# A change to a kernel

A Trainium2 kernel in Tile. Each change is traced through the code before it is run; then its result is given, and at the end why.

## The inputs

From the reference program:

~~~python
D_MODEL = 1024
BATCH = 1
SEQ = 1024
DEPTH = 2
F32 = jnp.float32
GDN_HEADS = 6
GDN_DK = 64
GDN_DV = 64
GDN_CONV = 5
GDN_CHUNK = 64
GDN_QK_W = GDN_HEADS * GDN_DK
GDN_W = GDN_HEADS * GDN_DV
GDN_QKV_W = 2 * GDN_QK_W + GDN_W
MLA_HEADS = 6
MLA_NOPE = 64
MLA_ROPE = 32
MLA_V = 64
MLA_Q_RANK = 192
MLA_KV_RANK = 128
MLA_QBLOCK = 128
ROPE_THETA = 10000.0
MLA_W = MLA_HEADS * MLA_V
RWKV_HEADS = 4
RWKV_HD = 64
RWKV_DECAY_LORA = 64
RWKV_ICLR_LORA = 64
RWKV_W = RWKV_HEADS * RWKV_HD
RWKV_SHIFT_W = 3 * RWKV_W + RWKV_DECAY_LORA + RWKV_ICLR_LORA
RWKV_LN_EPS = 64e-5
D_MIX = GDN_W + MLA_W + RWKV_W
NORM_EPS = 1e-6
N_IN = sum(width for _, width in IN_LAYOUT)
DEPTH_2 = 1
N_META = 16
D_CONV = D_MODEL
CONV_WIDTH = 31
HG_HEADS = 8
HG_DK = 128
HG_DV = D_MODEL // HG_HEADS
D_HK = HG_HEADS * HG_DK
D_HV = HG_HEADS * HG_DV
CHUNK = 64
EPS = 1e-6
SPLIT_SIZES = (D_CONV, D_CONV, D_CONV, D_HK, D_HK, D_HV, D_HV, D_MODEL, D_MODEL)
_first_inputs = second_inputs
def setup_inputs(seed=0):
    out = dict(first_inputs(seed))
    for name, value in second_inputs(seed + 1).items():
        if name != "x":
            out[name + "_2"] = value
    return out
def setup_inputs(seed=0):
    import zlib
    import numpy as np
    out = dict(_drawn_inputs(seed))
    spreads = {}
    factors = {'gdn_norm_g': 3.007,
     'mla_q_norm_g': 8.0,
     'mla_kv_norm_g': 8.0,
     'rwkv_k_k': 3.812,
     'rwkv_k_a': 3.398,
     'rwkv_ln_g': 4.195,
     'rwkv_ln_b': 3.82}
    for name, (base, spread) in spreads.items():
        noise = np.random.default_rng([zlib.crc32(name.encode()), seed]).standard_normal(out[name].shape)
        drawn = base * np.exp(spread * noise) if base else spread * noise
        out[name] = jnp.asarray(drawn.astype(out[name].dtype))
    for name, factor in factors.items():
        out[name] = (out[name] * factor).astype(out[name].dtype)
    return out
~~~

## The kernel

This version passes the check below. Parts that the changes do not touch are left out, as marked.

~~~python
# ... lines 1 to 3 stand in the diff
import concourse.bacc as bacc
import concourse.bass as bass
import concourse.tile as tile
from concourse import mybir
from concourse._compat import with_exitstack
from concourse.bass_utils import run_bass_kernel_spmd
F32 = mybir.dt.float32
F32R = mybir.dt.float32r
I32 = mybir.dt.int32
AF = mybir.ActivationFunctionType
ALU = mybir.AluOpType
AX = mybir.AxisListType
# ... lines 16 to 22 stand in the diff
HALVES = [slice(0, 512), slice(512, 1024)]
def constants():
    cols, at = [], {}
    def put(name, a):
        a = np.asarray(a, np.float32)
        if a.shape[0] < 128:
            a = np.concatenate([a, np.zeros((128 - a.shape[0], a.shape[1]), np.float32)])
        at[name] = (sum(c.shape[1] for c in cols), a.shape[1])
        cols.append(a)
    i64 = np.arange(64)
    le = (i64[:, None] <= i64[None, :]).astype(np.float32)
    gt = (i64[:, None] > i64[None, :]).astype(np.float32)
    z = np.zeros((64, 64), np.float32)
    put("ident", np.eye(128))
    put("eye2", np.concatenate([np.eye(64)] * 2))
    put("bones", np.kron(np.eye(2), np.ones((64, 64))))
    put("ones", np.ones((128, 128)))
    put("eps6s", np.full((128, 128), 1e-6))
    put("trif", np.block([[le, z], [z, le.T]]))
    put("mseg", np.block([[gt, z], [z, gt.T]]))
    put("tri", np.concatenate([le, le.T]))
    lt = gt.T
    part = np.zeros((128, 2))
    part[64:76, 0] = 1
    part[76:88, 1] = 1
    put("rowsel", part)
    put("eps6", np.full((128, 1), 1e-6))
    put("lnq", np.full((128, 1), math.log(0.125)))
    put("zero", np.zeros((128, 1)))
    put("one", np.ones((128, 1)))
    put("eps12", np.full((128, 1), 1e-12))
    put("epsr", np.full((128, 1), 64e-5))
    inv = (np.float32(10000.0) ** (-np.arange(16, dtype=np.float32) / np.float32(16))).astype(np.float32)
    fr = np.zeros((128, 2), np.float32)
    fr[64:80, 0] = fr[80:96, 0] = inv
    fr[64:80, 1], fr[80:96, 1] = -1, 1
    put("freq", fr)
    put("rwf", np.block([[le, lt], [le, lt]]))
    put("rwb", np.block([[le.T, gt], [le.T, gt]]))
    s_, t_ = np.arange(32)[:, None], np.arange(32)[None, :]
    fm = [np.eye(32)]
    for lv in (1, 2, 4, 8, 16):
        fm.append(((s_ // (2 * lv)) == (t_ // (2 * lv))) & ((s_ // lv) % 2 == 0) & ((t_ // lv) % 2 == 1))
    put("fine", np.tile(np.concatenate([m.astype(np.float32) for m in fm], 1), (4, 1)))
    return np.ascontiguousarray(np.concatenate(cols, 1)), at
CONST, CAT = constants()
def reset_mask(k, pool, n, first, step, dt=mybir.dt.bfloat16, tag="rm"):
    m = pool.tile([128, n], dt, tag=tag, name=k.name("rm"))
    k.nc.gpsimd.memset(m, 1.0)
    k.nc.gpsimd.memset(m[:, 0:1], 0.0)
    k.nc.gpsimd.memset(m[:, first::step], 0.0)
    return m
class K:
    def __init__(self, tc, ctx):
        self.tc, self.nc, self.ctx = tc, tc.nc, ctx
        self.n, self.csts = 0, {}
    def pool(self, name, bufs=1, **kw):
        return self.ctx.enter_context(self.tc.tile_pool(name=name, bufs=bufs, **kw))
    def c(self, name):
        a, n = CAT[name]
        t, first = self.csts["rw" if name in ("rwf", "rwb") else name if name == "fine" else ""]
        return t[:, a - first : a - first + n]
    def constants(self, pool, part, first, last):
        a, b = CAT[first][0], sum(CAT[last])
        t = pool.tile([128, b - a], F32, name=self.name("cst"))
        self.nc.sync.dma_start(t, self.cst_d[:, a:b])
        self.csts[part] = (t, a)
    def psum(self, ex, **banks):
        return [
            ex.enter_context(self.tc.tile_pool(name=self.name(nm), bufs=b, space=PSUM, reuse_waits="tile"))
            for nm, b in banks.items()
        ]
    def name(self, s):
        self.n += 1
        return f"{s}_{self.n}"
def b3(ap, n):
    return ap.unsqueeze(2).broadcast_to([ap.shape[0], ap.shape[1], n])
def rsqrt_to(k, out, src, bias_eps, bias_ln="zero", scale=1.0):
    nc = k.nc
    nc.scalar.activation(out, src, AF.Ln, bias=k.c(bias_eps), scale=scale)
    nc.scalar.activation(out, out, AF.Exp, bias=k.c(bias_ln), scale=-0.5)
def gdn_prep(k, misc, prm, eg_dram):
# ... lines 105 to 126 left out
    ps = k.ps.tile([128, 512], F32, tag="mm", name=k.name("ps"))
# ... lines 128 to 144 left out
    for i, m in enumerate(("trif", "mseg", "bones")):
# ... lines 146 to 158 left out
def gdn_front(k, hp, raw, prm, decays, eg_dram):
# ... lines 160 to 175 left out
        for sl in HALVES:
# ... lines 177 to 182 left out
    yield
# ... lines 184 to 193 left out
    def transposed(x, name):
        out = halves_of(g, n(name))
        for b in range(2):
# ... lines 197 to 201 left out
            for d, h in enumerate(dh):
# ... lines 203 to 218 left out
        ps = k.ps.tile([128, 512], F32, tag="mm", name=n("ps"))
        nc.tensor.matmul(ps, lhsT=k.c("mseg"), rhs=gt.rearrange("p n i -> p (n i)"), start=True, stop=True)
# ... lines 221 to 223 left out
    yield
    am = g.tile([128, 32, CH], F32, tag="b8", name=n("am"))
    for b in range(2):
# ... lines 227 to 230 left out
        for z in range(2):
            ps = k.ps.tile([128, 2, 4, CH], F32, tag="mm", name=n("ps"))
            for w, x in enumerate((kv, qv)):
# ... lines 234 to 237 left out
            for w in range(2):
                for a in range(2):
                    for d, (pv, av) in enumerate(blocks):
# ... lines 241 to 243 left out
    yield
# ... lines 245 to 259 left out
    yield
# ... lines 261 to 274 left out
        ps = k.ps.tile([128, 512], F32, tag="mm", name=n("ps"))
# ... lines 276 to 282 left out
        ps = k.ps.tile([128, 512], F32, tag="mm", name=n("ps"))
# ... lines 284 to 310 left out
    yield dict(u=vt, wt=gk, kd=kd, pt=pt, qg=q2, ge=ge)
def gdn_scan(k, hp, F, prm, y_out):
# ... lines 313 to 318 left out
        ps = k.pso.tile([128, 512], F32, tag="o", name=n("pso"))
# ... lines 320 to 331 left out
    for s in range(NST):
        after = (s + 1) % NST
# ... lines 334 to 353 left out
        if s in (9, 11):
            y.append(g.tile([128, 512], F32, tag="fx", name=n("y")))
# ... lines 356 to 360 left out
    for x in y:
        sq = g.tile([128, T + 4] if tag == "pad" else [128, 512], F32, tag=tag, name=n("sq"))[:, :512]
        nc.scalar.activation(sq, x, AF.Square)
        ps = k.pss.tile([128, 512], F32, tag="sc", name=n("ps"))
        nc.tensor.matmul(ps, lhsT=k.c("bones"), rhs=sq, start=True, stop=True)
        nc.scalar.activation(sq, ps, AF.Ln, bias=k.c("eps6"), scale=1.0 / 64)
        sqs.append(sq)
    for sl, x, sq in zip(HALVES, y, sqs):
# ... lines 369 to 415 left out
    for sl in HALVES:
# ... lines 417 to 421 left out
    for ps, sl in zip(pss, HALVES):
        nc.tensor.matmul(ps, lhsT=k.c("bones"), rhs=sq[:, sl], start=True, stop=True)
    for ps, sl in zip(pss, HALVES):
# ... lines 425 to 438 left out
def rwkv_early(k, gi, d, F, prm, P, w2a2, E):
# ... lines 440 to 453 left out
    for sl in HALVES:
        pss = [k.rx.tile([128, 512], F32, tag="mm", name=n("ps")) for _ in range(2)]
        for ps, h in zip(pss, (slice(0, 64), slice(64, 128))):
# ... lines 457 to 459 left out
        yield
# ... lines 461 to 471 left out
    for sl in HALVES:
# ... lines 473 to 489 left out
        for sl in HALVES:
# ... lines 491 to 499 left out
    for b in range(4):
        pss = [k.rx.tile([128, 512], F32, tag="mm", name=n("ps")) for _ in range(2)]
        for j in range(4):
            c = b * 4 + j
            for z, ps in enumerate(pss):
                h = slice(z * 64, z * 64 + 64)
                nc.tensor.matmul(ps[:, j * 128 : j * 128 + 128], lhsT=kbf[h, c], rhs=rkf[h, c], start=True, stop=True)
        for z, ps in enumerate(pss):
# ... lines 508 to 511 left out
            yield
# ... lines 513 to 520 left out
def rwkv_late(k, d, v_, E):
# ... lines 522 to 531 left out
    for b in range(4):
        ps = psum()
# ... lines 534 to 541 left out
        yield
    for b in range(4):
        cs = slice(b * 4, b * 4 + 4)
        ps = psum()
# ... lines 546 to 548 left out
        ps = psum()
# ... lines 550 to 552 left out
        yield
# ... lines 554 to 565 left out
    for b in range(2):
        ns = slice(b * 16, b * 16 + 16)
        ps = psum()
# ... lines 569 to 574 left out
        ps = psum()
# ... lines 576 to 581 left out
        yield
    for b in range(2):
        bs = slice(b * 8, b * 8 + 8)
        for z in range(2):
# ... lines 586 to 599 left out
            yield
        for what in range(3):
# ... lines 602 to 614 left out
            yield
def rwkv_scan(k, d, E, ys):
# ... lines 617 to 620 left out
    for s in range(1, NST - 1):
        ps = k.rx.tile([128, 512], F32, tag="mm", name=n("psg"))
# ... lines 623 to 625 left out
        yield
    for b in range(2):
        ps = k.rx.tile([128, 512], F32, tag="mm", name=n("psy"))
        last = 6 if d == 1 and b == 1 else 7
        for own in (True, False):
            for j in range(8):
                c = b * 8 + j
                s = c if d == 0 else 15 - c
                for i, z in enumerate(zr):
# ... lines 635 to 637 left out
                    elif s:
# ... lines 639 to 644 left out
        yield
# ... lines 646 to 656 left out
    for ps, sl in zip(pss, HALVES):
        nc.tensor.matmul(ps, lhsT=k.c("bones"), rhs=ys[:, sl], start=True, stop=True)
    sq = g.tile([128, T + 2], F32, tag="t4", name=n("sq"))[:, :T]
    for ps, sl in zip(pss, HALVES):
# ... lines 661 to 663 left out
    for sl in HALVES:
# ... lines 665 to 702 left out
def mla(k, pool, raw, prm, wuq, wukv, cs_d, y_out):
# ... lines 704 to 716 left out
    for sl in HALVES:
# ... lines 718 to 720 left out
    for sl in HALVES:
# ... lines 722 to 725 left out
        ps = k.mS.tile([128, 512], F32, tag="S", name=n("ps"))
        yield nc.tensor.matmul(ps, lhsT=k.c("ones"), rhs=s0, start=True, stop=False)
        yield nc.tensor.matmul(ps, lhsT=k.c("ones")[lo], rhs=s1[lo], start=False, stop=True)
# ... lines 729 to 733 left out
        ps = k.mS.tile([128, 512], F32, tag="S", name=n("ps"))
        yield nc.tensor.matmul(ps, lhsT=k.c("ones"), rhs=s0, start=True, stop=True)
        rsqrt_to(k, s0, ps, "eps6", scale=1.0 / 128)
        nc.vector.scalar_tensor_tensor(ckv[:, sl], ckv[:, sl], prm("kvng"), s0, op0=ALU.mult, op1=ALU.mult)
    for hp in range(3):
# ... lines 739 to 746 left out
        for b in range(2):
            ps = k.mT.tile([128, 512], F32, tag="T", name=n("ps"))
            for j in range(4):
                t = b * 4 + j
                yield nc.tensor.matmul(ps[:, j * 128 : j * 128 + 128], lhsT=ckv[:, t * 128 : t * 128 + 128], rhs=wv, start=True, stop=True)
# ... lines 752 to 757 left out
        def values(z, tp, p):
# ... lines 759 to 762 left out
            for b in range(4):
                ps = k.mT.tile([128, 512], F32, tag="T", name=n("ps"))
                for j in range(2):
                    kt = b * 2 + j
                    for i in range(2):
                        c = j * 256 + i * 128
                        yield nc.tensor.transpose(ps[:, c : c + 128], p[i][kt // 4][:, (kt % 4) * 128 : (kt % 4) * 128 + 128], k.c("ident"))
# ... lines 770 to 772 left out
                for j in range(2):
# ... lines 774 to 776 left out
                    for i, (o, l, r) in enumerate(two[::-1] if kt == 7 else two):
                        yield nc.tensor.matmul(o, lhsT=l, rhs=r[:, c], start=kt + i == 0, stop=kt + i == 8)
# ... lines 779 to 782 left out
        def queries(z, hf):
            sl = HALVES[hf]
            ps = k.mS.tile([128, 512], F32, tag="S", name=n("ps"))
            yield nc.tensor.matmul(ps[0:96], lhsT=wa[:, z * 96 : z * 96 + 96], rhs=cq0[:, sl], start=True, stop=False)
            yield nc.tensor.matmul(ps[0:96], lhsT=wb[:, z * 96 : z * 96 + 96], rhs=mc[lo, sl], start=False, stop=True)
# ... lines 788 to 790 left out
        before = ()
        yield from queries(0, 0)
        for z in range(2):
            for sl in HALVES:
                ps = k.mS.tile([128, 512], F32, tag="S", name=n("ps"))
                yield nc.tensor.matmul(ps[lo], lhsT=wk[:, z * 128 : z * 128 + 64], rhs=ckv[:, sl], start=True, stop=True)
                nc.scalar.activation(kh[lo, sl], ps[lo], AF.Copy)
                nc.vector.tensor_tensor(kl[lo, sl], ps[lo], kh[lo, sl].bitcast(F32), op=ALU.subtract)
            sums = g.tile([128, 8, 2], F32, tag="sums", name=n("sums"))
            for hf, sl in enumerate(HALVES):
                for tp in range(2):
                    if tp == 1 and z + hf < 2:
                        yield from queries(z + hf, 1 - hf)
                    pp = []
                    for i in range(2):
                        t = hf * 4 + tp * 2 + i
                        ts = slice(t * 128, t * 128 + 128)
                        pss = [k.mS.tile([128, 512], F32, tag="S", name=n("pss")) for _ in range(2)]
                        m = g.tile([128, 3], F32, tag="m", name=n("m"))
                        for h, ks in enumerate(HALVES):
                            for c, (qx, kx) in enumerate(((qh, kh), (qh, kl), (ql, kh))):
                                yield nc.tensor.matmul(pss[h], lhsT=qx[:, ts], rhs=kx[:, ks], start=c == 0, stop=c == 2)
                            nc.vector.reduce_max(m[:, h : h + 1], pss[h], axis=AX.X)
                        nc.vector.tensor_scalar(m[:, 2:3], m[:, 0:1], m[:, 1:2], -SCALE, op0=ALU.max, op1=ALU.mult)
                        p = [g.tile([128, 512], F32, tag="p", name=n("p")) for _ in range(2)]
                        for h in range(2):
                            nc.scalar.activation(p[h], pss[h], AF.Exp, bias=m[:, 2:3], scale=SCALE, accum_out=sums[:, t, h : h + 1])
                        pp.append(p)
                    yield from before
                    before = values(z, hf * 2 + tp, pp)
            nc.vector.tensor_tensor(rs[:, :, z], sums[:, :, 0], sums[:, :, 1], op=ALU.add)
        yield from before
        nc.vector.reciprocal(rs, rs)
        for b, sl in enumerate(HALVES):
            rr = g.tile([128, 4, 2, 64], F32, tag="p", name=n("rr"))
            nc.gpsimd.tensor_copy(rr, rs[:, b * 4 : b * 4 + 4].unsqueeze(3).broadcast_to([128, 4, 2, 64]))
            ps = k.mT.tile([128, 512], F32, tag="T", name=n("ps"))
            for j in range(4):
                yield nc.tensor.transpose(ps[:, j * 128 : j * 128 + 128], rr[:, j].rearrange("p h e -> p (h e)"), k.c("ident"))
            nc.vector.tensor_tensor(y[:, sl], y[:, sl], ps, op=ALU.mult)
        nc.sync.dma_start(y_out[hp], y)
def split_hi_lo(k, hi, lo, src, hi_eng="act", lo_eng="pool"):
    nc = k.nc
    if hi_eng == "act":
        first = nc.scalar.activation(hi, src, AF.Copy)
    else:
        first = getattr(nc, hi_eng).tensor_copy(hi, src)
    e = nc.gpsimd if lo_eng == "pool" else nc.vector
    e.tensor_tensor(lo, src, hi.bitcast(F32), op=ALU.subtract)
    return first
class Weight:
    def __init__(self, k, wsrc):
        self.k, self.src, self.parts, self.at = k, wsrc, [], {}
    def load(self, c):
        self.raw = self.k.wp.tile([128, 4, 128], F32, tag="wr", name=self.k.name("wr"))
        self.k.nc.sync.dma_start(self.raw, self.src[:, c * 4 : c * 4 + 4])
    def split(self, after=None):
        k = self.k
        p = [k.wp.tile([128, 4, 128], F32R, tag=t, name=k.name(t)) for t in ("wh", "wl")]
        first = split_hi_lo(k, *p, self.raw)
        if after is not None:
            k.tc.add_manual_dep(first.ins, after.ins.name, SYNC, reason="after the load")
        self.parts.append(p)
    def __call__(self, a):
        return lambda i: self.parts[i // 4][a][:, i % 4]
SYNC = mybir.DependencyInfo(mybir.DependencyClass.Sync, mybir.DependencyReason.DATA)
def product(k, ps, w, x, sl):
    nc = k.nc
    for i in range(8):
        for a, b in ((0, 0), (0, 1), (1, 0)):
            yield nc.tensor.matmul(ps, lhsT=w(a)(i), rhs=x[b](i)[:, sl], start=i == 0 and a == b, stop=i == 7 and a == 1)
def dense_steps(k, jobs, pieces=HALVES, wait=False):
    jobs = iter(jobs)
    def take():
        j = next(jobs, None)
        return j and (j, Weight(k, j[0]))
    cur = take()
    for c in range(2):
        cur[1].load(c)
        cur[1].split()
    while cur:
        (_, x, evac), w = cur
        nxt = take()
        if nxt:
            nxt[1].load(0)
        j, m = 0, 24 * len(pieces)
# ... lines 877 to 890 stand in the diff
        pass
def dense(k, wsrc, xh, xl, evac, pieces=HALVES):
    run(dense_steps(k, [(wsrc, ((lambda i: xh[:, i]), (lambda i: xl[:, i])), evac)], pieces))
# ... lines 894 to 912 stand in the diff
    def __init__(self, k, pool, tag, sq_tag=None, eng=None):
        self.k, self.pool, self.sq_tag, self.eng = k, pool, sq_tag, eng or k.nc.vector
        self.acc = pool.tile([128, T], F32, tag=tag, name=k.name("acc"))
        self.seen = set()
    def add(self, x, sl, g=None):
        nc, a = self.k.nc, self.acc[:, sl]
        first = (sl.start, sl.stop) not in self.seen
        self.seen.add((sl.start, sl.stop))
        if self.sq_tag:
            sq = a
            if not first:
                sq = self.pool.tile([128, 512], F32, tag=self.sq_tag, name=self.k.name("sq"))[:, : sl.stop - sl.start]
            nc.scalar.activation(sq, x, AF.Square, scale=1.0 if g is None else g)
            x = sq
        elif first:
            self.eng.tensor_copy(a, x)
        if not first:
            self.eng.tensor_tensor(a, a, x, op=ALU.add)
    def rows(self, ps, sl, start=True, stop=True, by="ones"):
        self.k.nc.tensor.matmul(ps, lhsT=self.k.c(by), rhs=self.acc[:, sl], start=start, stop=stop)
class Stream:
    def __init__(self, k, g=None):
        self.k, self.g, self.ctx = k, g, ExitStack()
        pool = self.ctx.enter_context(k.tc.tile_pool(name=k.name("xs"), bufs=1, side="right", reuse_waits="tile"))
        self.pool = Tagged(pool, dict(x=8, a1=1, a2=1, sq=2, r=2, nt=4))
        self.x = []
        self.s1 = Sums(k, self.pool, "a1", "sq", k.nc.gpsimd if g is not None else None)
        self.s2 = None if g is None else Sums(k, self.pool, "a2", "sq")
    def tile(self):
        t = self.pool.tile([128, T], F32, tag="x", name=self.k.name("x"))
        self.x.append(t)
        return t
    def done(self, i, sl):
        x = self.x[i][:, sl]
        if self.s2:
            self.s2.add(x, sl, self.g[:, i : i + 1])
        self.s1.add(x, sl)
    def split_norm(self, gcols, dst):
        k, nc = self.k, self.k.nc
        rs = []
        for sl in HALVES:
            ps = k.ps.tile([128, 512], F32, tag="mm", name=k.name("ps"))
            if self.s2:
                self.s2.rows(ps, sl, stop=False)
                self.s1.rows(ps, sl, start=False, by="eps6s")
            else:
                self.s1.rows(ps, sl)
            r = self.pool.tile([128, 512], F32, tag="r", name=k.name("r"))
            nc.scalar.activation(r, ps, AF.Ln, bias=k.c("eps12" if self.s2 else "eps6"), scale=1.0 / 1024)
            rs.append(r)
        for r in rs:
            nc.scalar.activation(r, r, AF.Exp, scale=-0.5)
        for r, sl in zip(rs, HALVES):
            for i in range(8):
                t = self.pool.tile([128, 512], F32, tag="nt", name=k.name("nt"))
                nc.vector.scalar_tensor_tensor(t, self.x[i][:, sl], gcols[:, i : i + 1], r, op0=ALU.mult, op1=ALU.mult)
                split_hi_lo(k, *dst(i, sl), t, lo_eng="pool" if i % 2 else "dve")
    def norm(self, gcols, out):
        k, nc = self.k, self.k.nc
        rs = []
        for sl in HALVES:
            ps = k.ps.tile([128, 512], F32, tag="mm", name=k.name("ps"))
            self.s1.rows(ps, sl)
            r = self.pool.tile([128, 512], F32, tag="r", name=k.name("r"))
            nc.scalar.activation(r, ps, AF.Ln, bias=k.c("eps6"), scale=1.0 / 1024)
            rs.append(r)
        for r in rs:
            nc.scalar.activation(r, r, AF.Exp, scale=-0.5)
        for r, sl in zip(rs, HALVES):
            for i in range(8):
                x = self.x[i][:, sl]
                nc.vector.scalar_tensor_tensor(x, x, gcols[:, i : i + 1], r, op0=ALU.mult, op1=ALU.mult)
                out(i, sl)
    def close(self):
        self.ctx.close()
NM = 16
T2 = T + NM
P3 = [slice(0, 352), slice(352, 696), slice(696, 1040)]
P2 = [slice(16, 528), slice(528, 1040)]
NCK = 8
def conv31(eng, out, pad, w, bias):
    eng.tensor_scalar(out, pad[:, 0:T], w[:, 0:1], bias, op0=ALU.mult, op1=ALU.add)
    for j in range(1, 31):
        eng.scalar_tensor_tensor(out, pad[:, j : j + T], w[:, j : j + 1], out, op0=ALU.mult, op1=ALU.add)
def hgrn_head(k, h, w4, hh, hl, prm, lbp, out_d):
# ... lines 998 to 1032 left out
        ps = k.ps.tile([128, 512], F32, tag="mm", name=n("ps"))
# ... lines 1034 to 1043 left out
    for li, lv in enumerate((0, 1, 2, 4, 8, 16, 32, 64)):
# ... lines 1045 to 1076 left out
        elif lv == 32:
# ... lines 1078 to 1096 left out
    S = g.tile([128, 128], F32, tag="S", name=n("S"))
    nc.scalar.activation(S, pk[:, 0:128], AF.Copy)
    for bk in range(2):
        po = k.pso.tile([128, 512], F32, tag="o", name=n("po"))
        for j in range(4):
# ... lines 1102 to 1104 left out
            nc.tensor.matmul(oc, lhsT=S, rhs=qe[:, c * 128 : c * 128 + 128], start=False, stop=True)
            if c < NCK - 1:
                pk = k.ps.tile([128, 512], F32, tag="mm", name=n("pk"))
                nc.tensor.matmul(pk[:, 0:128], lhsT=kt[:, c], rhs=vt[:, c], start=True, stop=True)
                S2 = g.tile([128, 128], F32, tag="S", name=n("S"))
                nc.vector.scalar_tensor_tensor(S2, S, el[:, c : c + 1], pk[:, 0:128], op0=ALU.mult, op1=ALU.add)
                S = S2
        sl = slice(bk * 512, bk * 512 + 512)
# ... lines 1113 to 1115 left out
        ps = k.ps.tile([128, 512], F32, tag="mm", name=n("ps"))
        nc.tensor.matmul(ps, lhsT=k.c("ones"), rhs=sq, start=True, stop=True)
# ... lines 1118 to 1121 left out
def second(k, xs, prm_d, prm_at, fng, meta, w_in, w_conv, w_rec, w_out, cw, out):
    tc, nc = k.tc, k.nc
    n = k.name
    with ExitStack() as lx:
# ... lines 1126 to 1150 left out
        with ExitStack() as hx:
# ... lines 1152 to 1173 left out
            with tc.tile_pool(name=n("w2"), bufs=1, reuse_waits="tile") as wpool, \
                    tc.tile_pool(name=n("hg"), bufs=1, reuse_waits="tile") as g:
                k.wp = Tagged(wpool, dict(wr=1, wh=3, wl=3, st=2))
                k.g = Tagged(g, dict(ug=2, pad=2, cw=2, ls=1, q=1, sg=1, f=1, vi=1, b=1, kk=1, vt=1, kt=1, qe=1, el=1, acc=1, d=2, o=1, S=2, sq=1))
                k.attn = []
                for i in range(2):
                    t = g.tile([128, NCK, 128], F32, name=n("attn"))
                    nc.gpsimd.memset(t, 0.0)
                    k.attn.append(t)
                cs, pads = {}, {}
                def spill(i, dst):
                    def evac(j, sl, ps):
                        st = k.wp.tile([128, 512], F32, tag="st", name=n("st"))
                        nc.scalar.activation(st, ps, AF.Sigmoid)
                        nc.sync.dma_start(dst[:, j * 512 : j * 512 + 512], st)
                    dense(k, w_in[i], hh, hl, evac, P2)
# ... lines 1190 to 1228 left out
                def gate_z(i):
                    nc.scalar.activation(cs[i], cs[i], AF.Silu, bias=pf("lnb")[:, i : i + 1])
                    def evac(j, sl, ps):
                        st = k.wp.tile([128, 512], F32, tag="st", name=n("st"))
                        nc.scalar.activation(st, ps, AF.Silu)
                        c = cs[i][:, j * 512 : j * 512 + 512]
                        nc.gpsimd.tensor_tensor(c, c, st, op=ALU.mult)
                    dense(k, w_in[16 + i], hh, hl, evac, P2)
# ... lines 1237 to 1251 left out
        with tc.tile_pool(name=n("fin"), bufs=1, reuse_waits="tile") as g, ExitStack() as px:
# ... lines 1253 to 1256 left out
            def split_all(get):
                his, los = [], []
                for i in range(8):
# ... lines 1260 to 1264 left out
                    his.append(hi)
                    los.append(lo)
# ... lines 1267 to 1273 left out
            def job1(i):
                t = cp.tile([128, T], F32, tag="c", name=n("mg"))
                z = load(sm[i])
                mg.append(t)
                return w_conv[i], hl1, lambda j, sl, ps: nc.vector.tensor_tensor(t[:, sl], ps, z[:, sl], op=ALU.mult)
            run(dense_steps(k, map(job1, range(8))))
            hl2 = split_all(lambda i: load(rd[i]))
            def job2(i):
                z = load(sr[i])
                def evac(j, sl, ps):
                    nc.vector.tensor_tensor(z[:, sl], ps, z[:, sl], op=ALU.mult)
                    nc.gpsimd.tensor_tensor(mg[i][:, sl], mg[i][:, sl], z[:, sl], op=ALU.add)
                return w_rec[i], hl2, evac
            run(dense_steps(k, map(job2, range(8))))
            hl3 = split_all(lambda i: mg[i])
            def job3(i):
                x = xs.tile()
                nc.sync.dma_start(x, xr[i])
                def evac(j, sl, ps):
                    nc.vector.tensor_tensor(x[:, sl], x[:, sl], ps, op=ALU.add)
                    xs.done(i, sl)
                return w_out[i], hl3, evac
            run(dense_steps(k, map(job3, range(8))))
            xs.norm(pf("fg"), lambda i, sl: nc.sync.dma_start(out[i][:, sl], xs.x[i][:, sl]))
            xs.close()
def lay_prm2(inp):
    q = lambda x: inp[x + "_2"]
    out, at = [], {}
    for nm, v in (("ng", q("norm_g")[0]), ("cb", q("conv_b")[0]), ("lng", q("ln_g")[0]), ("lnb", q("ln_b")[0]),
# ... lines 1303 to 1305 left out
        out.append(v.reshape(8, 128).T)
# ... lines 1307 to 1317 left out
def lay_prm1(inp, L):
    q = lambda x: inp[x][L]
    out, at = [], {}
    def put(nm, a):
        a = np.asarray(a, np.float32)
        if a.shape[0] < 128:
            a = np.concatenate([a, np.zeros((128 - a.shape[0], a.shape[1]), np.float32)])
        at[nm] = (sum(c.shape[1] for c in out), a.shape[1])
        out.append(a)
    def rows(v, base):
        a = np.zeros((128, 1), np.float32)
        a[base : base + v.size, 0] = v.reshape(-1)
        return a
    put("ng", q("norm_g").reshape(8, 128).T)
    cw = q("gdn_conv")
    put("cw", np.concatenate([cw[:, a * 384 + hp * 128 : a * 384 + hp * 128 + 128].T for hp in range(3) for a in range(3)], 1))
    put("dtb", rows(q("gdn_dt_bias"), 64))
    put("alog", rows(q("gdn_a_log"), 64))
    put("gng", np.tile(q("gdn_norm_g"), 2)[:, None])
    put("qng", np.stack([q("mla_q_norm_g")[:128], np.concatenate([q("mla_q_norm_g")[128:], np.zeros(64, np.float32)])], 1))
    put("kvng", q("mla_kv_norm_g")[:, None])
    def tiles7(m):
        return np.stack([m[768:896]] + [m[a * 256 + g * 128 : a * 256 + g * 128 + 128] for g in range(2) for a in range(3)], 1)
    put("mu0", tiles7(q("rwkv_mu")[0]))
    put("mu1", tiles7(q("rwkv_mu")[1]))
    put("w0", q("rwkv_w0").reshape(4, 128).T)
    put("a0", q("rwkv_a0").reshape(4, 128).T)
    for x in ("k_k", "k_a", "r_k", "ln_g", "ln_b"):
        put(x, q("rwkv_" + x).reshape(2, 128).T)
    w2 = np.concatenate([q("rwkv_w2").transpose(1, 0, 2), q("rwkv_a2").transpose(1, 0, 2)], 0).reshape(128, 512)
    put("w2a2", w2)
    return np.ascontiguousarray(np.concatenate(out, 1)), at
def cols1():
    off, at = 0, {}
    for nm, w in (("gate", 1024), ("q", 384), ("k", 384), ("v", 384), ("a", 12), ("b", 12), ("cq", 192), ("ckv", 128),
                  ("kr", 32), ("r", 256), ("rk", 256), ("rv", 256), ("wd", 64), ("ad", 64)):
        at[nm] = off
        off += w
    r = lambda nm, a, n: list(range(at[nm] + a, at[nm] + a + n))
    c = r("cq", 128, 64) + r("a", 0, 12) + r("b", 0, 12) + [-1] * 8 + r("kr", 0, 32)
    for hp in range(3):
        for nm in "qkv":
            c += r(nm, hp * 128, 128)
    c += r("wd", 0, 64) + r("ad", 0, 64)
    for g in range(2):
        for nm in ("r", "rk", "rv"):
            c += r(nm, g * 128, 128)
    c += r("cq", 0, 128) + r("ckv", 0, 128)
    c += r("gate", 0, 1024)
    return np.array(c)
TI = dict(misc=0, gdn=1, wdad=10, rw=11, cq0=17, ckv=18, gate=19)
def lay_w(w, cols=None):
    if cols is not None:
        z = np.concatenate([w, np.zeros((w.shape[0], 1), w.dtype)], 1)
        w = z[:, cols]
    n = w.shape[1] // 128
    return np.ascontiguousarray(w.reshape(8, 128, n, 128).transpose(2, 1, 0, 3))
def layer(k, L, xs, x_in, x_out, prm_d, prm_at, w_in, w_out, wuq, wukv, cs, next_g):
    tc, nc = k.tc, k.nc
    n = k.name
    with ExitStack() as lx:
        pool = lambda nm, **kw: lx.enter_context(tc.tile_pool(name=n(nm), bufs=1, reuse_waits="tile", **kw))
        lp = pool("lp")
        k.small = lp
        npr = prm_at["w2a2"][0]
        prm = lp.tile([128, npr], F32, tag="prm", name=n("prm"))
        nc.sync.dma_start(prm, prm_d[:, :npr])
        pf = lambda nm: prm[:, prm_at[nm][0] : prm_at[nm][0] + prm_at[nm][1]]
        dp = pool("dp", space=DRAM)
        proj = [dp.tile([128, T], F32, name=n("proj")) for _ in range(NT1)]
        ys = [dp.tile([128, T], F32, name=n("yd")) for _ in range(8)]
        eg = dp.tile([12, T], F32, name=n("eg"))
        with ExitStack() as hx:
            k.pss, k.pso, k.ps, k.psd = k.psum(hx, pss=1, pso=1, ps=3, psd=2)
            hp_ = hx.enter_context(tc.tile_pool(name=n("h"), bufs=1, reuse_waits="tile"))
            hh = hp_.tile([128, 8, T], F32R, name=n("hh"))
            hl = hp_.tile([128, 8, T], F32R, name=n("hl"))
            xs.split_norm(pf("ng"), lambda i, sl: (hh[:, i, sl], hl[:, i, sl]))
            xs.close()
            with ExitStack() as gx:
                wpool = gx.enter_context(tc.tile_pool(name=n("w"), bufs=1, reuse_waits="tile"))
                k.wp = Tagged(wpool, dict(wr=1, wh=3, wl=3, st=1))
                def job(i):
                    def evac(hf, sl, ps):
                        st = k.wp.tile([128, 512], F32, tag="st", name=n("st"))[:, : sl.stop - sl.start]
                        nc.scalar.activation(st, ps, AF.Silu if i >= TI["gate"] else AF.Copy)
# ... lines 1404 to 1410 stand in the diff
                    fronts = [gdn_front(k, hp, [proj[1 + 3 * hp + a] for a in range(3)], pf, decays, eg) for hp in range(3)]
                    next(fronts[0])
                    misc = k.g.tile([128, T], F32, tag="b4", name=n("misc"))
                    nc.sync.dma_start(misc, proj[0])
                    decays.extend(gdn_prep(k, misc, pf, eg))
# ... lines 1416 to 1425 stand in the diff
            k.g = Tagged(rp, RWKV_BUFS, {x: r2 for x in ("ga", "gb", "vz", "lan", "xl", "lt")})
            k.rm = reset_mask(k, rp, T, 0, CH)
            k.constants(rp, "rw", "rwf", "rwb")
            P = rwkv_prep(k, proj[TI["wdad"]], pf)
            w2a2 = rp.tile([128, 2, 256], F32, name=n("w2a2"))
            nc.sync.dma_start(w2a2.rearrange("p d c -> p (d c)"), prm_d[:, npr:])
            steps = mla(k, mp, [proj[0], proj[TI["cq0"]], proj[TI["ckv"]]], pf, wuq, wukv, cs, ys[3:6])
            Fs, Es, yts = {}, {}, {}
            def part(x):
                w, u = x[0], int(x[1])
                gi, d = u // 2, u % 2
                if w == "F":
                    Fs[u] = rwkv_features(k, u, [proj[TI["rw"] + 3 * u + a] for a in range(3)], pf, P)
                elif w == "V":
                    Fs[u]["v"] = load_shifted(k, proj[TI["rw"] + 3 * u + 2], pf, 3 + 3 * u, P["c0"], "f4")
                elif w == "E":
                    Es[u] = {}
                    yield from rwkv_early(k, gi, d, Fs[gi], pf, P, w2a2, Es[u])
                elif w == "L":
                    yield from rwkv_late(k, d, Fs[gi]["v"], Es[u])
                elif w == "S":
                    if d == 0:
                        yts[gi] = k.g.tile([128, T], F32, tag="f4", name=n("ys"))
                    yield from rwkv_scan(k, d, Es[u], yts[gi])
                elif w == "O":
                    rwkv_finish(k, u, Fs[u], pf, P, yts[u], ys[6 + u])
            for x in SEQ_B.split():
                weave([(int(p[2:] or 1), part(p)) for p in x.split("+")], steps)
            run(steps)
        xs = Stream(k, next_g)
        with tc.tile_pool(name=n("o"), bufs=1, reuse_waits="tile") as g, ExitStack() as px:
            (k.psd,) = k.psum(px, psd=4)
            k.wp = Tagged(g, dict(wr=2, wh=4, wl=4, y=2, sg=2, mh=8, ml=8))
            mh, ml = [], []
            for i in range(8):
                y, sg = (k.wp.tile([128, T], F32, tag=t, name=n(t)) for t in ("y", "sg"))
                nc.sync.dma_start(y, ys[i])
                nc.sync.dma_start(sg, proj[TI["gate"] + i])
                nc.vector.tensor_tensor(y, y, sg, op=ALU.mult)
                h, l = (k.wp.tile([128, T], F32R, tag=t, name=n(t)) for t in ("mh", "ml"))
                for sl in HALVES:
                    split_hi_lo(k, h[:, sl], l[:, sl], y[:, sl], lo_eng="pool" if i % 2 else "dve")
                mh.append(h)
                ml.append(l)
            def job(i):
                x = xs.tile()
                nc.sync.dma_start(x, x_in[i])
                def evac(hf, sl, ps):
                    nc.vector.tensor_tensor(x[:, sl], x[:, sl], ps, op=ALU.add)
                    xs.done(i, sl)
                    if hf == 1 and x_out:
                        nc.sync.dma_start(x_out[i], x)
                return w_out[i], ((lambda j: mh[j]), (lambda j: ml[j])), evac
            run(dense_steps(k, map(job, range(8))))
        return xs
@with_exitstack
def hybrid_kernel(ctx, tc, A, at1, at2, out):
    nc = tc.nc
    k = K(tc, ctx)
    cp = k.pool("cp")
    k.cst_d = A["cst"]
    k.constants(cp, "", "ident", "freq")
    o = at2["fng"][0]
    fng = cp.tile([128, 8], F32, name="fng")
    nc.sync.dma_start(fng, A["prm_2"][:, o : o + 8])
    dp = k.pool("dpx", space=DRAM)
    x = [A["xT"][i] for i in range(8)]
    cs = dp.tile([64, T], F32, name="cs")
    with tc.tile_pool(name="rows0", bufs=1, reuse_waits="tile") as rows:
        k.rows = rows
        ct = rows.tile([128, T], F32, name="ct")
        rope_tables(k, A["pos"], ct)
        nc.sync.dma_start(cs, ct[64:128])
    xs = Stream(k)
    for i in range(8):
        t = xs.tile()
        for sl in HALVES:
            nc.sync.dma_start(t[:, sl], x[i][:, sl])
            xs.done(i, sl)
    for L in range(2):
# ... lines 1506 to 1544 left out
~~~

## The check

Each version is built for the chip and then run in the instruction-level simulator with its race detector on. The run must end, and the outputs must be finite and agree with the reference within bounds. A version can fail by a data race, a semaphore race, a deadlock, NaN or inf, wrong values, a read of memory that it has not written, or a refusal by the build. The simulator fills memory that was never written with NaN and refuses most reads of bytes that still belong to an earlier tile. Tile gives a tile its slot at its first write; tiles of one tag take their slots in the order in which the code first writes them, while other ready work may be reordered; a deadlock over slots is found when the kernel is built. The race detector takes semaphore waits and drains, with what follows from them, as order. Queue order serves between TensorE's matmuls and transposes, except in the row-tile case below; on another engine it does not order a compute instruction's write after an earlier compute instruction's read, whatever the distance. It also counts as data races, when nothing orders them, two engines on one PSUM bank and 32-partition quadrant, reads included; two matmuls from different row tiles of one tiling mode into one bank and quadrant; and two Pool instructions in which different Q7 cores both read or both write the same 16 partitions, the cores being counted from each operand's start partition. A wait on an engine's compute instruction covers its earlier compute instructions. Most reads of SBUF or PSUM bytes last written under another tensor's name are refused, padding included.

## Change 1, to the kernel above

~~~diff
--- before.py
+++ after.py
@@ -1,3 +1,4 @@
+import itertools
 import math
 from contextlib import ExitStack
 import numpy as np
@@ -16,7 +17,7 @@
 PSUM = bass.MemoryType.PSUM
 DRAM = bass.MemoryType.DRAM
 T = 1024
-SEQ_A = "0 0 1 1 1 0 1 S0 2 2 2 1 2 S1 2 S2"
+SEQ_A = "0 0 T3 1 1 1 0 1 S0 T3 2 2 2 1 2 S1 2 S2"
 SEQ_B = "F0 V0 E0 E1 F1 L0 S0+L12 V1 S1+E22 E3 L2 S2+L32 O0 S3 O1"
 NST = 16
 CH = 64
@@ -877,14 +878,15 @@
         for hf, sl in enumerate(pieces):
             ps = k.psd.tile([128, 512], F32, tag="d", name=k.name("psd"))[:, : sl.stop - sl.start]
             for ins in product(k, ps, w, x, sl):
-                yield ins
                 j += 1
                 if nxt and j == 12:
                     nxt[1].split(ins if wait else None)
                     nxt[1].load(1)
                 elif nxt and j == m - 10:
                     nxt[1].split(ins if wait else None)
-            evac(hf, sl, ps)
+                if j == 24 * (hf + 1):
+                    evac(hf, sl, ps)
+                yield ins
         cur = nxt
 def run(steps):
     for _ in steps:
@@ -894,19 +896,11 @@
 def paced(k, steps):
     nc = k.nc
     ticks = []
-    left = 0
     for j, ins in enumerate(steps):
-        if j < 4 * 48:
-            yield ins
-            continue
-        if left == 0:
-            left = 1 if j < 20 * 48 else 2
-            window = 4 - left
-            if len(ticks) >= window:
-                k.tc.add_manual_dep(ins.ins, ticks[-window].ins.name, SYNC, reason="pace")
+        if j % 2 == 0 and j >= 4:
+            k.tc.add_manual_dep(ins.ins, ticks[-2].ins.name, SYNC, reason="pace")
         yield ins
-        left -= 1
-        if left == 0:
+        if j % 2:
             ticks.append(nc.sync.nop())
             k.tc.add_manual_dep(ticks[-1].ins, ins.ins.name, SYNC, reason="pace")
 class Sums:
@@ -1404,7 +1398,9 @@
                         nc.sync.dma_start(proj[i][:, sl], st)
                     return w_in[i], ((lambda j: hh[:, j]), (lambda j: hl[:, j])), evac
                 steps = dense_steps(k, map(job, ORDER), wait=True)
-                run(paced(k, steps))
+                tiles = lambda n: run(itertools.islice(steps, n * 48))
+                tiles(4)
+                steps = paced(k, steps)
                 with tc.tile_pool(name=n("g"), bufs=1, reuse_waits="tile") as g:
                     k.g = Tagged(g, GDN_BUFS)
                     decays = []
@@ -1416,10 +1412,13 @@
                     next(fronts[0])
                     F = [None] * 3
                     for x in SEQ_A.split():
-                        if x[0] == "S":
+                        if x[0] == "T":
+                            tiles(int(x[1:]))
+                        elif x[0] == "S":
                             gdn_scan(k, int(x[1]), F[int(x[1])], pf, ys[int(x[1])])
                         else:
                             F[int(x)] = next(fronts[int(x)])
+                    run(steps)
         with ExitStack() as px:
             k.mT, k.mS, k.rx, k.mo = k.psum(px, mT=2, mS=2, rx=3, mo=1)
             rp, r2, mp = (px.enter_context(tc.tile_pool(name=n(x), bufs=1, reuse_waits="tile")) for x in ("r", "s", "m"))
~~~

### Trace

1. The hunks in order.
   - `import itertools` is added.
   - `SEQ_A` gains two `T3` tokens.
   - `dense_steps` moves `yield ins` behind the split, load and evac work, and evac now fires inside the loop at `j == 24 * (hf + 1)`. It touches `psd` tag "d" and the `wp` tags wr, wh, wl, st.
   - `paced` becomes a fixed pair scheme with SP nops as ticks and manual deps on matmuls.
   - `layer` replaces `run(paced(...))` by `tiles(4)` and a rebinding of `steps`.
   - The `SEQ_A` loop handles "T", and `run(steps)` follows it. This moves where the DRAM `proj` tiles are written relative to the GDN reads.

2. Evac placement. `j` is set to 0 once per job and `product` yields 8 × 3 = 24 matmuls per piece. At hf=0 the evac fires at j = 24, at hf=1 at j = 48, and with three pieces the third at 72. The last matmul of a piece is i=7, (a,b)=(1,0), which carries `stop=True`, and it has been traced when evac runs. The old evac also stood after all 24. At j = 12 and j = m-10 = 38 no evac falls, so the order of matmul, split, load and evac is the old one. The other callers (`dense`, job1 to job3, the output projection) exhaust their generators through `run`, so they see no change.

3. Counting in `tiles`. `islice(steps, 4 * 48)` takes exactly 192 items and does not fetch item 193. Item 192 is yielded only after its evac, so the fourth output tile's store to `proj` is already traced. Had the yield stayed in front, the second half of that tile would lack its store at the pause; the moved yield closes this. The lambda's parameter `n` hides `k.name` only inside itself. `steps` is looked up at each call, so after the rebinding `tiles(3)` draws from `paced`, while `paced` holds the original generator as its argument.

4. `paced` by hand. It starts counting at matmul 192 as j=0.
   - j=0 to 3: no dep; after j=1 tick 0, after j=3 tick 1.
   - j=4: `ticks[-2]` is tick 0, tied to matmul 1.
   - j=6: three ticks exist, and `ticks[-2]` is tick 1.
   - `tiles(3)` takes 144 items and stops at j=143 before its tick. On resumption tick 71 is made, and j=144 takes `ticks[-2]`, which is tick 70.
   
   With 27 tiles (TI gate=19 plus eight gate tiles), 23 × 48 = 1104 remain, and the last index 1103 is odd. The list is never too short. Every dep goes from an earlier nop to a later matmul, and each nop depends on a matmul before it.

5. Can the late tick form a cycle on the SP queue? The tick now follows work traced at its matmul: after index 11 come the split and `load(1)`, after 23 and 47 the evac and its `dma_start`. The load waits on the split that reads wr; that split waits on matmul 11 and on a third wh slot, freed by the previous job's last matmul that reads wh. The store waits on ACT, which waits on the stopping matmul. None of these wait on a matmul gated by the tick that follows them. The tick at the pause is traced behind GDN's SP DMAs, and GDN needs only earlier dense work, so it too points backwards. Deps added to an already traced matmul fall on even indices, while split and evac fall on the odd indices 11, 23, 37, 47, so nothing is traced in between.

6. Slots while dense is paused. At a pause `psd` tiles are evacuated and `st` has been stored. The next job's two weight parts sit in wh and wl, since the splits at 12 and 38 ran inside the current job. The fourth wh tile takes the slot of part 0, whose last reader is matmul 36, traced before the split at 38. The wr tile is read by its split before the next load writes it. The printed GDN lines draw from `k.g`, `k.ps`, `k.pss` and `k.pso`, which are other pools than `psd` and `wp`. Every tile's readers are therefore traced before the next tile that needs its slot, and no hold-and-wait appears. `wpool` lives in `gx`, outside the `g` block, so it stays open until `run(steps)`.

7. Does GDN read `proj` before it is written? Formerly all writes were traced first; now they are not.
   - The two advances of `fronts[0]` before the loop read proj[1..3] and `misc` reads proj[0], after four tiles.
   - Front 1 first runs at the "1" after the first T3, so seven tiles are done; it reads proj[4..6].
   - Front 2 first runs after the second T3, so ten tiles are done; it reads proj[7..9].
   
   The counts match exactly, provided `ORDER` begins with {0,1,2,3}, then {4,5,6}, then {7,8,9}. The definition of `ORDER` is left out, so this point cannot be closed by a printed line. The old `if j < 4 * 48` left exactly four tiles unpaced, which fits the first group.

8. Generator counts. The printed `gdn_front` has five yields. Front 0 is advanced twice before the loop and three times in `SEQ_A`; fronts 1 and 2 appear five times each. The final dict lands in `F` before S0, S1 and S2. "T3" gives `int("3")`, and the "T" test comes before the numeric branch.

9. Ends and memory rules. `run(steps)` drains the remaining 17 tiles inside the `g` block, before phase B reads proj[10] to proj[18] and before the output stage reads the gate tiles. `psd` banks are separate from GDN's banks, so interleaving puts no new pair on one bank. A nop on sync touches no memory. The Trainium skill's page on PSUM warns that an increment on a trailing nop on the producer's own queue is no completion signal. Here the nop sits on SP behind a Sync dep on the matmul itself and only paces, while data order comes from the tile tracking.

10. Weighing. The riskiest new access is front 1's read of proj[4..6] after seven tiles. Evac before yield and the 48-step count close the count, and only the unseen `ORDER` remains; a wrong order would give a read of unwritten DRAM. No cycle, bank conflict or slot fault follows from the printed lines, so the forecast is a pass.

Verdict before the run: it passes the check (chance of passing: 80 in 100).

### Result

The version passed the check. It also gave the right result on a Trainium2 chip.

## Why change 1 passed

A near version produced NaN or inf:

~~~text
NonfiniteError: proj_36_181 has 65536 nan elements, 50%
~~~

From that version to this one:

~~~diff
--- before.py
+++ after.py
@@ -879,5 +879,4 @@
             ps = k.psd.tile([128, 512], F32, tag="d", name=k.name("psd"))[:, : sl.stop - sl.start]
             for ins in product(k, ps, w, x, sl):
-                yield ins
                 j += 1
                 if nxt and j == 12:
@@ -886,5 +885,7 @@
                 elif nxt and j == m - 10:
                     nxt[1].split(ins if wait else None)
-            evac(hf, sl, ps)
+                if j == 24 * (hf + 1):
+                    evac(hf, sl, ps)
+                yield ins
         cur = nxt
 def run(steps):
@@ -893,4 +894,14 @@
 def dense(k, wsrc, xh, xl, evac, pieces=HALVES):
     run(dense_steps(k, [(wsrc, ((lambda i: xh[:, i]), (lambda i: xl[:, i])), evac)], pieces))
+def paced(k, steps):
+    nc = k.nc
+    ticks = []
+    for j, ins in enumerate(steps):
+        if j % 2 == 0 and j >= 4:
+            k.tc.add_manual_dep(ins.ins, ticks[-2].ins.name, SYNC, reason="pace")
+        yield ins
+        if j % 2:
+            ticks.append(nc.sync.nop())
+            k.tc.add_manual_dep(ticks[-1].ins, ins.ins.name, SYNC, reason="pace")
 class Sums:
     def __init__(self, k, pool, tag, sq_tag=None, eng=None):
@@ -1390,4 +1401,5 @@
                 tiles = lambda n: run(itertools.islice(steps, n * 48))
                 tiles(4)
+                steps = paced(k, steps)
                 with tc.tile_pool(name=n("g"), bufs=1, reuse_waits="tile") as g:
                     k.g = Tagged(g, GDN_BUFS)
~~~

The change traces the GDN reads of `proj` between groups of dense output tiles, so at each pause the last tile of the group must already have its second-half store traced. `tiles(4)` draws 4 × 48 = 192 items through `itertools.islice` and leaves the generator suspended at the 192nd yield.

With `if j == 24 * (hf + 1): evac(hf, sl, ps)` ahead of `yield ins`, the copy and `nc.sync.dma_start(proj[i][:, sl], st)` of that half precede the suspension.

The near version yielded first and called `evac(hf, sl, ps)` after the inner loop. There, item 192 suspended the generator before the second evac, and the store was traced only at the next draw, after the GDN read.

A `proj` tile holds 128 × 1024 = 131072 elements. One unstored half is 128 × 512 = 65536, which is the count and the 50% in the message. Which pause left `proj_36_181` incomplete is not named; likely it was the last tile of a group.

The near version also lacked `paced`, but its deps only add order and store nothing. The deciding rule comes from the code (a generator's suspension point and trace order); the message confirms the half tile. The earlier kernel was protected because `run(paced(k, steps))` drained everything before GDN.

The trace in hindsight. Step 3 decided the case: it counted 192 items and said that with the yield in front "the second half of that tile would lack its store at the pause", which the near version's message bears out. The pacing counts of step 4 hold on recount: tick 71 is made on resumption, j=144 takes tick 70, and 23 × 48 = 1104. Step 7 rested on the left-out definition of `ORDER`, and step 8 on printed yields only, with lines of `gdn_front` left out. The pass settles both doubts in the simulator, and the chip run also gave the right result.

To carry over. When a fully drained generator is changed to be drawn in counted portions with readers traced in between, check that the last item's follow-up work, here the evacuation and store, stands before its yield.
